# Stick-breaking attention: suffix sums accumulated into the score banks, with retimed per-head work

A Trainium2 kernel in Tile, reviewed for correctness before it was run.

## The reference

~~~python
import math
import jax, jax.numpy as jnp
from jax import lax
import numpy as np
D_MODEL = 2048
BATCH = 1
SEQ = 512
DEPTH = 1
N_META = 16
ATTN_WIDTH = D_MODEL // 2
CONV_WIDTH = D_MODEL - ATTN_WIDTH
HEAD_DIM = 128
N_ATTN_HEADS = ATTN_WIDTH // HEAD_DIM
CONV_K = 3
D_FF = -(-(8 * D_MODEL) // (3 * 256)) * 256
Q_BLOCK = 128
IN_COLS = 3 * ATTN_WIDTH + 3 * CONV_WIDTH
EPS = 1e-6
kernel_name = "hymba_stickbreak_shortconv_swiglu"
def _rmsnorm(x, g):
    xf = x.astype(jnp.float32)
    y = xf * lax.rsqrt(jnp.mean(xf * xf, axis=-1, keepdims=True) + EPS)
    return (y * g.astype(jnp.float32)).astype(x.dtype)
def _stick_breaking_block(q_blk, k_ctx, v_ctx, q_start):
    nq = q_blk.shape[1]
    nk = k_ctx.shape[1]
    z = jnp.einsum('bqhd,bkhd->bhqk', q_blk.astype(jnp.float32),
                   k_ctx.astype(jnp.float32)) / math.sqrt(HEAD_DIM)
    qpos = q_start + jnp.arange(nq)
    kpos = jnp.arange(nk)
    causal = kpos[None, :] < qpos[:, None]
    log_beta = jax.nn.log_sigmoid(z)
    log_keep = jnp.where(causal, jax.nn.log_sigmoid(-z), 0.0)
    log_pass = lax.cumsum(log_keep, axis=3, reverse=True) - log_keep
    w = jnp.where(causal, jnp.exp(log_beta + log_pass), 0.0)
    o = jnp.einsum('bhqk,bkhd->bqhd', w, v_ctx.astype(jnp.float32))
    return o.astype(q_blk.dtype)
def _stick_breaking_attention(q, k, v):
    bounds = [(0, N_META)] + [(N_META + i * Q_BLOCK, N_META + (i + 1) * Q_BLOCK)
                              for i in range(SEQ // Q_BLOCK)]
    outs = [_stick_breaking_block(q[:, s:e], k[:, :e], v[:, :e], s) for s, e in bounds]
    return jnp.concatenate(outs, axis=1)
def _causal_dwconv(u, w):
    rhs = w[:, None, :].astype(u.dtype)
    return lax.conv_general_dilated(
        u, rhs, window_strides=(1,), padding=[(CONV_K - 1, 0)],
        dimension_numbers=('NWC', 'WIO', 'NWC'), feature_group_count=u.shape[-1])
def setup_inputs(seed: int = 0) -> dict:
    key = jax.random.key(seed)
    ks = jax.random.split(key, 16)
    f32 = jnp.float32
    def gain(k, shape):
        return 1.0 + 0.02 * jax.random.normal(k, shape, f32)
    return {
        "x": jax.random.normal(ks[0], (BATCH, SEQ, D_MODEL), f32),
        "meta_tokens": jax.random.normal(ks[1], (N_META, D_MODEL), f32),
        "g_mix": gain(ks[2], (DEPTH, D_MODEL)),
        "w_in": jax.random.normal(ks[3], (DEPTH, D_MODEL, IN_COLS), f32) * D_MODEL ** -0.5,
        "g_q": gain(ks[4], (DEPTH, HEAD_DIM)),
        "g_k": gain(ks[5], (DEPTH, HEAD_DIM)),
        "conv_w": jax.random.normal(ks[6], (DEPTH, CONV_K, CONV_WIDTH), f32) * CONV_K ** -0.5,
        "g_attn_out": gain(ks[7], (DEPTH, ATTN_WIDTH)),
        "g_conv_out": gain(ks[8], (DEPTH, CONV_WIDTH)),
        "w_out": jax.random.normal(ks[9], (DEPTH, D_MODEL, D_MODEL), f32) * D_MODEL ** -0.5,
        "g_ffn": gain(ks[10], (DEPTH, D_MODEL)),
        "w_gate": jax.random.normal(ks[11], (DEPTH, D_MODEL, D_FF), f32) * D_MODEL ** -0.5,
        "w_up": jax.random.normal(ks[12], (DEPTH, D_MODEL, D_FF), f32) * D_MODEL ** -0.5,
        "w_down": jax.random.normal(ks[13], (DEPTH, D_FF, D_MODEL), f32) * D_FF ** -0.5,
    }
def reference(x, meta_tokens, g_mix, w_in, g_q, g_k, conv_w, g_attn_out, g_conv_out,
              w_out, g_ffn, w_gate, w_up, w_down):
    b = x.shape[0]
    meta = jnp.broadcast_to(meta_tokens.astype(x.dtype)[None], (b, N_META, D_MODEL))
    h = jnp.concatenate([meta, x], axis=1)
    L = h.shape[1]
    for l in range(DEPTH):
        n = _rmsnorm(h, g_mix[l])
        p = n @ w_in[l]
        q, k, v, gb, gc, u = jnp.split(
            p, np.cumsum([ATTN_WIDTH, ATTN_WIDTH, ATTN_WIDTH, CONV_WIDTH, CONV_WIDTH]), axis=-1)
        q = _rmsnorm(q.reshape(b, L, N_ATTN_HEADS, HEAD_DIM), g_q[l])
        k = _rmsnorm(k.reshape(b, L, N_ATTN_HEADS, HEAD_DIM), g_k[l])
        v = v.reshape(b, L, N_ATTN_HEADS, HEAD_DIM)
        o_attn = _stick_breaking_attention(q, k, v).reshape(b, L, ATTN_WIDTH)
        o_conv = gb * _causal_dwconv(gc * u, conv_w[l])
        o = jnp.concatenate([_rmsnorm(o_attn, g_attn_out[l]),
                             _rmsnorm(o_conv, g_conv_out[l])], axis=-1)
        h = h + o @ w_out[l]
        n2 = _rmsnorm(h, g_ffn[l])
        h = h + (jax.nn.silu(n2 @ w_gate[l]) * (n2 @ w_up[l])) @ w_down[l]
    return h[:, N_META:]
_drawn_inputs = setup_inputs
def setup_inputs(seed=0):
    import zlib
    import numpy as np
    out = dict(_drawn_inputs(seed))
    spreads = {}
    factors = {'g_q': 8.0, 'g_k': 8.0, 'g_attn_out': 5.297, 'g_conv_out': 5.618, 'g_ffn': 5.113}
    for name, (base, spread) in spreads.items():
        noise = np.random.default_rng([zlib.crc32(name.encode()), seed]).standard_normal(out[name].shape)
        drawn = base * np.exp(spread * noise) if base else spread * noise
        out[name] = __import__('jax').numpy.asarray(drawn.astype(out[name].dtype))
    for name, factor in factors.items():
        out[name] = (out[name] * factor).astype(out[name].dtype)
    return out
~~~

## The kernel before

This version passed the check below.

Parts that the change does not touch are left out, as marked.

~~~python
import math
from contextlib import ExitStack
import concourse.bass as bass
import concourse.tile as tile
from concourse import mybir
from concourse.masks import make_identity
from concourse._compat import with_exitstack
F32 = mybir.dt.float32
F32R = mybir.dt.float32r
AF = mybir.ActivationFunctionType
ALU = mybir.AluOpType
PSUM = bass.MemoryType.PSUM
P = 128
D = 2048
SEQ = 512
META = 16
L = META + SEQ
HEADS = 8
FF = 5632
KT = D // P
FT = FF // P
CHUNKS = (4, 6, 6, 6)
T2 = SEQ // 2
EPS = 1e-6
Q0 = [0, 112, 240, 368, 496]
@with_exitstack
def hybrid_layer(ctx: ExitStack, tc: tile.TileContext, xT, w_in, w_out, w_gu, w_down, vecs, out):
    nc = tc.nc
    ve, sc, gp, pe = nc.vector, nc.scalar, nc.gpsimd, nc.tensor
    def open_pool(name, bufs=1, **kw):
        return tc.alloc_tile_pool(name=name, bufs=bufs, reuse_waits="tile", **kw)
    keep = ctx.enter_context(tc.tile_pool(name="keep", bufs=1))
# ... lines 33 to 35 left out
    rpool = open_pool("rpool", side="right")
    const = open_pool("const", side="right")
    tmp = open_pool("tmp", side="right")
    pp = open_pool("pp", 2, space=PSUM)
    sm = open_pool("sm", 4, space=PSUM)
    n_tmp = [0]
    def t512(cols=SEQ, tag="t", bufs=6):
        n_tmp[0] += 1
        return tmp.tile([P, cols], F32, tag=tag, bufs=bufs, name=f"tmp{n_tmp[0]}")
    def small(name):
        return sm.tile([P, 512], F32, tag="sm", name=name)
    vec = keep.tile([P, 75], F32, name="vec")
    nc.sync.dma_start(vec, vecs)
    sc.preload_act_table_set("natural_log_exp_and_others")
    g_mix, g_ffn = vec[:, 0:16], vec[:, 16:32]
    g_att, g_cnv = vec[:, 32:40], vec[:, 40:48]
    g_q, g_k = vec[:, 48:49], vec[:, 49:50]
    cw = vec[:, 50:74]
    ones = const.tile([P, P], F32, name="ones")
    ve.memset(ones, 1.0)
    one = const.tile([P, 1], F32, name="one")
    ve.memset(one, 1.0)
    warm = small("warm")
    for i in range(10):
        pe.matmul(warm[:, :P], ones, ones, start=True, stop=True)
    ident = const.tile([P, P], F32, name="ident")
    make_identity(nc, ident)
    later = const.tile([P, P], F32, name="later")
    gp.affine_select(
        out=later, in_=ones, pattern=[[-1, P]], compare_op=ALU.is_gt, fill=0.0, base=0,
        channel_multiplier=1,
    )
    carry = const.tile([P, P], F32R, name="carry")
    ve.tensor_copy(carry, later)
    ve.tensor_copy(carry[0:1, :], ones[0:1, :])
    ones_r = keep.tile([P, P], F32R, name="ones_r")
    ve.tensor_copy(ones_r, ones)
    later_r = const.tile([P, P], F32R, name="later_r")
    ve.tensor_copy(later_r, later)
    gq_s = const.tile([P, 1], F32, name="gq_s")
    ve.tensor_scalar(gq_s, g_q, 1.0 / math.sqrt(P), None, ALU.mult)
    acc_h = hpool.tile([P, SEQ], F32, name="acc_h")
    hpool.tile([P, 24], F32, name="pad_h")
    sw_in = sw.tile([P, 6 * 8 * P], F32, name="sw_in")
    sw_split = sw.tile([P, 6 * 8 * P], F32R, name="sw_split")
    def w_place(t, n, i):
        return t[:, i * n * P : (i + 1) * n * P]
    FIRST = ((0, 2), (2, 4), (4, 8), (8, 12), (12, 16))
    CB = 2
    OUT_TILES = [k + 8 * half for k in range(8) for half in (1, 0)]
    groups_w = [
        [w_in[c, b] for c in (16, *(c + j for j in range(1, HEADS) for c in (8, 0, 16)), 32, 40, *range(24, 24 + CB)) for b in range(2)],
        [w_out[OUT_TILES[2 * i + t], b] for i in range(KT // 2) for t, b in (((0, 0), (1, 0), (0, 1), (1, 1)) if not i else ((0, 0), (0, 1), (1, 0), (1, 1)))],
    ]
    assert all(len(g) % 4 == 0 for g in groups_w)
    pairs = []
    for j in range(1, HEADS):
        pairs.append((8, [w_in[c + j, b] for b in range(2) for c in (32, 40)]))
        if j >= CB and j % 2:
            pairs.append((8, [w_in[c, b] for b in range(2) for c in (23 + j, 24 + j)]))
    CONV = len(pairs)
# ... lines 97 to 111 left out
    QUADS = ("11", "12", "22", "21")
    SIX = CONV + FT + KT // 4
# ... lines 114 to 118 left out
    pieces += [("pair", i, s) for i in range(CONV, len(pairs)) for s in range(7)]
    quads, sums, split_w, used, wide, raws = {}, {}, [], [0], {}, []
    S_AHEAD = 2
    def load_first(i):
        _, a, b = pieces[i]
        at = w_place(sw_in, 8, 2 + (i + 1) % 2 * 2 + a // 8)
        raws.append(at[:, a % 8 * P : (a % 8 + b - a) * P])
        src = w_in[i % 2 * -8 + 8, a // 8][:, a % 8 * P : (a % 8 + b - a) * P]
        tc.keep_in_program_order(nc.sync.dma_start(raws[i], src))
# ... lines 128 to 130 left out
    def load_quad(i, q):
        if i < len(pairs):
            n, srcs = pairs[i]
            quads[i, q] = quad_place(i, q)
            src, dst = srcs[("11", "12", "21", "22").index(q)], quads[i, q]
            if len(src.shape) == 3:
                dst = dst.rearrange("p (t c) -> p t c", t=2)
            nc.sync.dma_start(dst, src)
    def load_wide(g, i):
        if i < len(groups_w[g]):
# ... lines 141 to 143 left out
    def load_next(i, q):
# ... lines 145 to 151 left out
        else:
            load_quad(i + 1 + (m + 2) // 4, QUADS[(m + 2) % 4])
    def split_quad(src, n, half=None):
        if half is None:
            at = (len(split_w) + 1) % (S_AHEAD + 1) * 16 * P
            hi, lo = (sw_split[:, at + i * n * P : at + (i + 1) * n * P] for i in range(2))
        else:
            at = half * 8 * P
            hi, lo = (sw_split[:, at + i * 4 * P : at + (i * 4 + n) * P] for i in range(2))
        sc.copy(hi, src)
        ve.tensor_tensor(lo, src, hi.bitcast(F32), ALU.subtract)
        split_w.append((hi, lo))
    def add_quads(i, name, a, b):
        n = pairs[i][0]
        sums[name] = w_place(sw_in, n, (4 if n == 8 else 6) + ((name == "t3") ^ i % 2))
        return ve.tensor_tensor(sums[name], a, b, ALU.add)
    def add_t3(i, b):
        t3 = add_quads(i, "t3", b["12"], b["22"])
# ... lines 170 to 172 left out
    def add_last(i, b):
        ve.tensor_tensor(sums["t2"], sums["t2"], b["21"], ALU.add)
        load_next(i, "21")
    FIRST_ORDER = (5, 0, 1, 2, 3, 4, 6)
    def prepare():
        kind, i, s = pieces[len(split_w)]
        with tc.high_priority():
            if kind == "first":
                at = len(split_w)
                split_quad(raws[at], s - i, at % 6)
                if at + 1 == n_first:
                    for i in (2, 3):
                        tc.keep_in_program_order(load_wide(0, i))
# ... lines 186 to 200 left out
            elif s == 1:
                split_quad(sums["t1"], n)
                sums["t2"] = sums["t1"]
                ve.tensor_tensor(sums["t2"], sums["t2"], b["22"], ALU.add)
                if not swapped:
                    add_t3(i, b)
            elif s == 2:
                split_quad(sums["t2"], n)
                if swapped:
                    add_t3(i, b)
# ... lines 211 to 213 left out
            elif s == 4:
                split_quad(sums["t3"], n)
            elif s == 5:
                split_quad(b["21"], n)
                if not swapped:
                    add_last(i, b)
            else:
                if swapped:
                    add_last(i, b)
                split_quad(sums["t2"], n)
                if i + 1 == SIX:
                    load_quad(SIX + 1, QUADS[1])
    def next_w():
        ahead = max(min(n_first, used[0] + 6), used[0] + 1 + S_AHEAD)
        if used[0] < n_first:
            ahead = min(ahead, n_first + 1)
        while len(split_w) < min(len(pieces), ahead):
            if n_first < len(split_w) <= n_first + S_AHEAD:
                with tc.issue_after(read_q0[3].ins):
                    prepare()
            else:
# ... lines 235 to 237 left out
    waiting = []
    def after(k_tiles, work):
        waiting.append([k_tiles, work])
    def tick():
# ... lines 242 to 247 left out
    def product_steps(parts, acts, n):
        k, last = 0, n - 1
        while k <= last:
            hi, lo = next_w()
            ws = [(hi[:, a : a + P], lo[:, a : a + P]) for a in range(0, hi.shape[-1], P)]
            for n_part, (ps, a, b) in enumerate(parts):
                for i, (wh, wl) in enumerate(ws):
                    ah, al = acts[k + i]
                    pe.matmul(ps, wh, ah[:, a:b], start=k + i == 0, stop=False)
                    pe.matmul(ps, wh, al[:, a:b], start=False, stop=False)
                    pe.matmul(ps, wl, ah[:, a:b], start=False, stop=k + i == last)
                    if (n_part * len(ws) + i + 1) % len(parts) == 0:
                        tick()
            k += len(ws)
            yield
    def product(parts, acts):
        for _ in product_steps(parts, acts, len(acts)):
            pass
    def split(hi, lo, src, eng=ve):
        return sc.copy(hi, src), eng.tensor_tensor(lo, src, hi.bitcast(F32), ALU.subtract)
    def rsqrt(dst, v, n, y=None, t=None, eng=ve, times=None):
        y = t512(n, "r", 3) if y is None else y
        t = t512(n, "r", 3) if t is None else t
        sc.activation(y[:, :n], v, AF.Ln)
        sc.activation(y[:, :n], y[:, :n], AF.Exp, scale=-0.5)
        sc.activation(t[:, :n], y[:, :n], AF.Square)
        if times is not None:
            eng.tensor_tensor(y[:, :n], y[:, :n], times, ALU.mult)
        eng.scalar_tensor_tensor(t[:, :n], t[:, :n], -0.5, v, ALU.mult, ALU.mult)
        eng.scalar_tensor_tensor(dst, t[:, :n], 1.5, y[:, :n], ALU.add, ALU.mult)
    def square_sum(acc, src, first, s=None, eng=gp):
        if first:
            sc.activation(acc, src, AF.Square)
        else:
            s = t512(src.shape[-1], "r", 3)[:, : src.shape[-1]] if s is None else s
            sc.activation(s, src, AF.Square)
            eng.tensor_tensor(acc, acc, s, ALU.add)
    dram = ctx.enter_context(tc.tile_pool(name="dram", bufs=1, space=bass.MemoryType.DRAM))
    accp = open_pool("accp")
    xpool = open_pool("xpool", KT, side="right")
    H = L // 2
    n_tiles = [npool.tile([P, 2, L + 48], F32R, name=f"n{k}")[:, :, 40:] for k in range(KT)]
    n_parts = [[t[:, part] for part in range(2)] for t in n_tiles]
    npool.tile([P, 52], F32, name="pad_n")
    n_hl = []
    accs = [rpool.tile([P, L], F32, name=f"acc_x{i}") for i in range(2)]
    acc = accs[0]
    ms, r, eps_r2, r2 = accs[1], rpool.tile([P, L], F32, name="r"), accs[1], acc
    def x_scale():
        ve.tensor_tensor(acc, acc, accs[1], ALU.add)
        for a in (0, H):
            ps = small(f"ssx{a}")
            pe.matmul(ps[:, :H], ones, acc[:, a : a + H], start=True, stop=True)
            ve.tensor_scalar(ms[:, a : a + H], ps[:, :H], 1.0 / D, EPS, ALU.mult, ALU.add)
        rsqrt(r, ms, L)
        gp.tensor_scalar(eps_r2, ms, EPS, 0.0, ALU.mult, ALU.add)
        gp.tensor_tensor(r2, r, r, ALU.mult)
    xts = []
    def load_x(k):
        xts.append(xpool.tile([P, L], F32, tag="xt", name=f"xt{k}"))
        nc.sync.dma_start(xts[k], xT[k])
    def split_x(k):
        nh, nl = (t[:, :L] for t in n_parts[k])
        g = g_mix[:, k : k + 1]
        sc.activation(nh, xts[k], AF.Copy, scale=g)
        ve.scalar_tensor_tensor(nl, xts[k], g, nh.bitcast(F32), ALU.mult, ALU.subtract)
        n_hl.append((nh, nl))
    def square_x(k):
        if k < 2:
            sc.activation(accs[k], xts[k], AF.Square)
        else:
            s = t512(L, "r", 3)
            sc.activation(s, xts[k], AF.Square)
            ve.tensor_tensor(accs[k % 2], accs[k % 2], s, ALU.add)
    def flat(ps):
        return ps.rearrange("p a b -> p (a b)")[:, T2 : T2 + L]
# ... lines 324 to 327 left out
    def read_qk(ps, g, cols):
        raw = t512(L, "e", 2)[:, :cols]
        s = t512(L, "e2", 2)[:, :cols]
        sc.activation(s, ps, AF.Square)
        last = sc.activation(raw, ps, AF.Copy, scale=g)
        return raw, s, cols, last
    pk0 = pp.tile([P, 2, 512], F32, tag="pp", name="pk0")
    pq0 = pp.tile([P, 2, 512], F32, tag="pp", name="pq0")
# ... lines 336 to 339 left out
    for a, b in FIRST:
# ... lines 341 to 344 left out
        for k in range(max(a, 1), b):
            load_x(k)
    with tc.high_priority(1 << 20):
        for i in range(2):
            tc.keep_in_program_order(load_wide(0, i))
# ... lines 350 to 355 left out
    for k in range(6):
        square_x(k)
    with tc.issue_after(read_k0[3].ins):
        for k in range(6, KT):
            square_x(k)
    after(16, x_scale)
    xpool.release()
    apool = open_pool("apool", side="right")
    kns = [apool.tile([P, 640], F32, name=f"kn{i}") for i in range(1)]
    for t in kns:
        gp.memset(t[:, L:640], 0.0)
    for tag, n in (("kh", 384), ("kl", 384), ("sh", L), ("sl", L), ("qn", SEQ), ("qh", SEQ), ("ql", SEQ), ("bh", 288), ("bl", 288), ("sp", 1344)):
        apool.tile([P, n], F32 if tag in ("qn", "sp") else F32R, tag=tag, name=f"first_{tag}")
    accp.tile([P, 48], F32, name="pad_acc")
    acc_c = accp.tile([P, SEQ], F32, name="acc_c")
    acc_a = accp.tile([P, SEQ], F32, name="acc_a")
    stpool = open_pool("stpool")
    N = T2 + 2
    C0 = META - 2
    mix_dram = dram.tile([P, 4, 8, 2 * N], F32R, name="mix_dram")
    MIX_AT = (1, 2, 0, 3)
    xpool2 = open_pool("xpool2")
    oa_dram = [dram.tile([P, 2, SEQ], F32R, name=f"oa_dram{h}") for h in range(HEADS)]
    def stage(name):
        return stpool.tile([P, 4 * N], F32R, tag="st_o", bufs=2, name=name)
    xs = {}
    def load_mix(k):
        xs[k] = xpool2.tile([P, 4, N], F32, tag="x", name=f"x_mix{k}")
        for m in range(4):
            at = C0 + m % 2 * T2
            tc.keep_in_program_order(nc.sync.dma_start(xs[k][:, m], xT[k + m // 2 * 8][:, at : at + N]))
    def mix_x(k):
        x = xs[k]
        for i in range(2):
            sc.activation(x[:, 2 * i : 2 * i + 2], x[:, 2 * i : 2 * i + 2], AF.Copy, scale=g_mix[:, k + 8 * i : k + 8 * i + 1])
        a0, a1, b0, b1 = (x[:, m] for m in range(4))
        ve.tensor_tensor(b1, b1, a1, ALU.subtract)
        ve.tensor_tensor(a1, a0, a1, ALU.subtract)
        ve.scalar_tensor_tensor(a0, b1, -1.0, a0, ALU.mult, ALU.subtract)
        ve.scalar_tensor_tensor(b0, a0, -1.0, b0, ALU.mult, ALU.subtract)
        for m in (2, 0):
            st = stage(f"st_x{k}_{m}").rearrange("p (a b n) -> p a b n", a=2, b=2)
            split(st[:, :, 0], st[:, :, 1], x[:, m : m + 2])
            gp.dma_start(mix_dram[:, 2 - m : 4 - m, k], st.rearrange("p a b n -> p a (b n)"))
    def qk_norm(read, dst, parts_of, name, then=None):
        raw, s, cols = read[:3]
        sh = apool.tile([P, L], F32R, tag="sh", name=f"sh_{name}")[:, :cols]
        sl = apool.tile([P, L], F32R, tag="sl", name=f"sl_{name}")[:, :cols]
        cuts = [(0, cols)] if cols == SEQ else [(0, T2), (T2, L)]
        split(sh, sl, s)
        def finish():
            v = t512(L, "v", 2)[:, :cols]
            for a, b in cuts:
                q = small(f"ss_{name}{a}")[:, : b - a]
                pe.matmul(q, ones_r, sh[:, a:b], start=True, stop=False)
                pe.matmul(q, ones_r, sl[:, a:b], start=False, stop=True)
                ve.scalar_tensor_tensor(
                    v[:, a:b], q, 1.0 / P, eps_r2[:, L - cols + a : L - cols + b], ALU.mult, ALU.add
                )
            rsqrt(dst, v, cols, times=raw)
            hi, lo, n = parts_of
            last = split(hi, lo, dst[:, :n])
            if then:
                with tc.issue_after(last[0].ins), tc.issue_after(last[1].ins):
                    then()
        return finish
    SEG = [(0, 512), (512, 912), (912, 1344)]
    def head(h):
        if h:
            pk = pp.tile([P, 2, 512], F32, tag="pp", name=f"pk{h}")
            product(parts_of_all(pk), n_hl)
        read = read_qk(flat(pk), g_k, L) if h else read_k0
        kn = kns[0]
        kh = apool.tile([P, 384], F32R, tag="kh", name=f"kh{h}")
        kl = apool.tile([P, 384], F32R, tag="kl", name=f"kl{h}")
        after(8 if h else 19, qk_norm(read, kn[:, :L], (kh, kl, 384), f"k{h}"))
        if h:
            load_mix(h - 1)
            pq = pp.tile([P, 2, 512], F32, tag="pp", name=f"pq{h}")
            product([(pq[:, 0, :], META, L)], n_hl)
        read = read_qk(pq[:, 0, :], gq_s, SEQ) if h else read_q0
        qn = apool.tile([P, SEQ], F32, tag="qn", name=f"qn{h}")
        qh = apool.tile([P, SEQ], F32R, tag="qh", name=f"qh{h}")
        ql = apool.tile([P, SEQ], F32R, tag="ql", name=f"ql{h}")
        after(9 if h else 22, qk_norm(read, qn, (qh, ql, SEQ), f"q{h}", (lambda: mix_x(h - 1)) if h else None))
        pv = pp.tile([P, 2, 512], F32, tag="pp", name=f"pv{h}")
        product(parts_of_all(pv), n_hl)
        vt = t512(L, "e", 2)
        with tc.high_priority(0 if h else 1 << 20):
            ve.tensor_tensor(vt[:, :L], flat(pv), r, ALU.mult)
        after(6 if h else 15, lambda: attend(h, kn, kh, kl, qn, qh, ql, vt))
    def attend(h, kn, kh, kl, qn, qh, ql, vt):
        ta, tb = small(f"va{h}"), small(f"vb{h}")
        for b in range(4):
            pe.transpose(ta[:, b * P : (b + 1) * P], vt[:, b * P : (b + 1) * P], ident)
        pe.transpose(tb[:16, :P], vt[:, 512:L], ident)
        vh = apool.tile([P, 384], F32R, tag="vh", name=f"vh{h}")
        vl = apool.tile([P, 384], F32R, tag="vl", name=f"vl{h}")
        v32 = apool.tile([P, 256], F32, tag="v32", name=f"v32{h}")
        split(vh, vl, ta[:, :384])
        ve.tensor_copy(v32[:, :P], ta[:, 384:512])
        ve.tensor_copy(v32[:16, P:], tb[:16, :P])
        zs = []
        for b in range(3):
            z = small(f"z{h}_{b}")
            kk, q0 = slice(b * P, (b + 1) * P), Q0[b]
            n = SEQ - q0
            pe.matmul(z[:, :n], kh[:, kk], qh[:, q0:], start=True, stop=False)
            pe.matmul(z[:, :n], kh[:, kk], ql[:, q0:], start=False, stop=False)
            pe.matmul(z[:, :n], kl[:, kk], qh[:, q0:], start=False, stop=True)
            zs.append(z)
        z = zs[2]
        pe.matmul(z[:, 272:416], kn[:, 384:512], qn[:, 368:], start=True, stop=True)
        pe.matmul(z[:, 416:432], kn[:, 512:640], qn[:, 496:], start=True, stop=True)
        lw = apool.tile([P, 1344], F32, tag="lw", name=f"lw{h}")
        sp = apool.tile([P, 1344], F32, tag="sp", name=f"sp{h}")
        lb = apool.tile([P, 1344], F32, tag="lb", name=f"lb{h}")
        def causal(t, s):
            regions = {0: [(0, 112, 16)], 1: [(0, P, 0)], 2: [(0, P, 0), (272, 400, 0), (416, 432, 0)]}
            for a, b, base in regions[s]:
                v = t[:, SEG[s][0] + a : SEG[s][0] + b]
                gp.affine_select(
                    out=v, in_=v, pattern=[[1, b - a]], compare_op=ALU.is_gt, fill=0.0,
                    base=base, channel_multiplier=-1,
                )
        hl, ws = [None] * 3, [None] * 3
        for s in (2, 1, 0):
            a, b = SEG[s]
            z = zs[s][:, : b - a]
            sc.activation(lw[:, a:b], z, AF.Abs)
            sc.activation(lw[:, a:b], lw[:, a:b], AF.Exp, scale=-1.0)
            sc.activation(lw[:, a:b], lw[:, a:b], AF.Ln, bias=one[:, 0:1])
            ve.scalar_tensor_tensor(sp[:, a:b], z, 0.0, lw[:, a:b], ALU.max, ALU.add)
            ve.scalar_tensor_tensor(lb[:, a:b], z, 0.0, lw[:, a:b], ALU.min, ALU.subtract)
            causal(sp, s)
            th = apool.tile([P, b - a], F32R, tag=f"th{s}", name=f"sph{h}_{s}")
            tl = apool.tile([P, b - a], F32R, tag=f"tl{s}", name=f"spl{h}_{s}")
            split(th, tl, sp[:, a:b])
            hl[s] = (th, tl)
            if s == 2:
                late = lw[:, a : a + 288]
                ve.tensor_copy(late[:, :P], sp[:, 1184:1312])
                ve.tensor_tensor(late[:, P:144], sp[:, 1312:1328], sp[:, 1328:1344], ALU.add)
                gp.memset(late[:, 144:272], 0.0)
                ve.tensor_copy(late[:, 272:], sp[:, 1328:1344])
                bh = apool.tile([P, 288], F32R, tag="bh", name=f"bh{h}")
                bl = apool.tile([P, 288], F32R, tag="bl", name=f"bl{h}")
                split(bh, bl, late)
            else:
                gp.memset(lw[0:1, a : a + Q0[s + 1] - Q0[s]], 0.0)
        def sums(s):
            a, b = SEG[s]
            th, tl = hl[s]
            c = small(f"c{h}_{s}")
            if s == 2:
                pe.matmul(c[:, :432], later_r, th, start=True, stop=False)
                pe.matmul(c[:, :432], later_r, tl, start=False, stop=False)
                pe.matmul(c[:, P:416], ones_r, bh, start=False, stop=False)
                pe.matmul(c[:, P:416], ones_r, bl, start=False, stop=True)
            else:
                pe.matmul(c[:, : b - a], carry, th, start=True, stop=False)
                pe.matmul(c[:, : b - a], carry, tl, start=False, stop=True)
            if s:
                n, (a0, b0) = SEQ - Q0[s], SEG[s - 1]
                th, tl = hl[s - 1]
                ve.tensor_tensor(lw[0:1, b0 - n : b0], c[0:1, :n], sp[0:1, a : a + n], ALU.add)
                split(th[0:1, :], tl[0:1, :], lw[0:1, a0:b0])
                after(6, lambda: sums(s - 1))
            ve.tensor_tensor(lb[:, a:b], lb[:, a:b], c[:, : b - a], ALU.subtract)
            sc.activation(lw[:, a:b], lb[:, a:b], AF.Exp)
            causal(lw, s)
            n = (512, 400, 272)[s]
            th = apool.tile([P, b - a], F32R, tag=f"th{s}", name=f"wh{h}_{s}")
            tl = apool.tile([P, b - a], F32R, tag=f"tl{s}", name=f"wl{h}_{s}")
            split(th[:, :n], tl[:, :n], lw[:, a : a + n])
            ws[s] = (th[:, :n], tl[:, :n])
            if s == 0:
                after(11, lambda: mix(ws))
        def mix(ws):
            o = small(f"o{h}")
            for b in range(3):
                kk, q0 = slice(b * P, (b + 1) * P), Q0[b]
                th, tl = ws[b]
                pe.matmul(o[:, q0:], vh[:, kk], th, start=b == 0, stop=False)
                pe.matmul(o[:, q0:], vh[:, kk], tl, start=False, stop=False)
                pe.matmul(o[:, q0:], vl[:, kk], th, start=False, stop=False)
            pe.matmul(o[:, Q0[3] :], v32[:, :P], lw[:, 1184:1328], start=False, stop=False)
            pe.matmul(o[:, Q0[4] :], v32[:16, P:], lw[:16, 1328:1344], start=False, stop=True)
            g = g_att[:, h : h + 1]
            st = stage(f"st_o{h}")[:, : 2 * SEQ].rearrange("p (a b) -> p a b", a=2)
            sc.activation(st[:, 0], o, AF.Copy, scale=g)
            ve.scalar_tensor_tensor(st[:, 1], o, g, st[:, 0].bitcast(F32), ALU.mult, ALU.subtract)
            square_sum(acc_a, o, h == 0)
            gp.dma_start(oa_dram[h], st)
        after(14, lambda: sums(2))
    for h in range(HEADS):
        head(h)
    def token_scale(acc, dst, count, name, work, eng=ve, in_order=False):
        sh, sl, v, y, t = work
        split(sh, sl, acc, eng)
        ps = small(f"ss_{name}")
        first_sum = pe.matmul(ps, ones_r, sh, start=True, stop=False)
        if in_order:
            tc.keep_in_program_order(first_sum)
        pe.matmul(ps, ones_r, sl, start=False, stop=True)
        ve.tensor_scalar(v, ps, 1.0 / count, EPS, ALU.mult, ALU.add)
        rsqrt(dst, v, SEQ, y, t, eng)
    def cu_product(name):
        ps = pp.tile([P, 2, 512], F32, tag="pp", name=name)
        product([(ps[:, t, :N], C0 + t * T2, C0 + t * T2 + N) for t in range(2)], n_hl)
        return ps
    def conv3(y, cu, j):
        sc.activation(y, cu[:, :SEQ], AF.Copy, scale=cw[:, 3 * j : 3 * j + 1])
        for t in (1, 2):
            ve.scalar_tensor_tensor(y, cu[:, t : t + SEQ], cw[:, 3 * j + t : 3 * j + t + 1], y, ALU.mult, ALU.add)
    def gated(p, j, y, gb, s):
        ve.tensor_tensor(p, y, gb, ALU.mult)
        square_sum(acc_c, p, j == 0, s, ve)
        sc.activation(p, p, AF.Copy, scale=g_cnv[:, j : j + 1])
    load_mix(7)
    after(19, lambda: mix_x(7))
    pc = cu_product("pc0")
    cu0 = t512(L, "e", 2)[:, : SEQ + 2]
# ... lines 579 to 585 left out
    pb = pp.tile([P, 2, 512], F32, tag="pp", name="pb0")
# ... lines 587 to 594 left out
    def oc_slot(i, dt, name):
        return ocpool.tile([P, SEQ], dt, tag=f"oc{i}", name=name)
    OC_ORDER = (0, 1, 2, 3, 4, 5, 7, 6)
    ocf = {0: oc_slot(0, F32, "p0")}
    gated(ocf[0], 0, y0, gb0, t512(L, "r", 3)[:, :SEQ])
    tmp.release()
    const.release()
    mixp = open_pool("mixp")
    mixed = [[mixp.tile([P, 4, 2, N], F32R, name=f"mixed{i}_{m}") for m in range(2)] for i in (1, 2, 3)]
    for i, t in enumerate(mixed):
        for m in range(2):
            with tc.high_priority(1 << 20):
                gp.dma_start(t[m].rearrange("p k a n -> p k (a n)"), mix_dram[:, MIX_AT[i], 4 * m : 4 * m + 4])
    ctmp = open_pool("ctmp", side="right")
    def raw_block(kh, th, a=0, n=N):
        at = C0 + th * T2 + a
        return lambda part, k: n_parts[k + 8 * kh][part][:, at : at + n]
    def mixed_block(t, a=0, n=N):
        return lambda part, k: t[k // 4][:, k % 4, part, a : a + n]
    def last_block(a=0, n=N):
        return lambda part, k: n_parts[k][part][:, C0 + N + a : C0 + N + a + n]
    def conv_acts(a=0, n=N):
        return [
# ... lines 618 to 623 left out
    CN = SEQ + 2
    gb1 = oc_slot(7, F32, "gb1")
    pb = pp.tile([P, 2, 512], F32, tag="pp", name="pb1")
# ... lines 627 to 632 left out
    for k in range(8):
        tc.keep_in_program_order(gp.dma_start(n_tiles[k][:, :, C0 + N : C0 + 2 * N], mix_dram[:, MIX_AT[3], k].rearrange("p (a n) -> p a n", a=2)))
    sides_c = ctmp.tile([P, 3, N], F32, name="sides_c")
    def wide_product(ps, acts):
        hi, lo = next_w()
        for n, (k, ah, al) in enumerate(acts):
            kk = slice(k * P, (k + 1) * P)
            pe.matmul(ps, hi[:, kk], ah, start=n == 0, stop=False)
            pe.matmul(ps, hi[:, kk], al, start=False, stop=False)
            pe.matmul(ps, lo[:, kk], ah, start=False, stop=n == 7)
            tick()
    def block_product(ps, act, start):
        hi, lo = next_w()
        i = pieces[used[0] - 1][1]
        m = max(1, ps.shape[-1] // T2)
        cols = ps.shape[-1] // m
        n = pairs[i][0] // m
        for j in range(m):
            p, skip = ps[:, j * cols : (j + 1) * cols], m > 1 or not start
            for k in range(n):
                kk = slice((j * n + k) * P, (j * n + k + 1) * P)
                ah, al = act(0, k), act(1, k)
                pe.matmul(p, hi[:, kk], ah, start=start and j == k == 0, stop=False, skip_group_check=skip)
                pe.matmul(p, hi[:, kk], al, start=False, stop=False, skip_group_check=skip)
                pe.matmul(p, lo[:, kk], ah, start=False, stop=k == n - 1, skip_group_check=skip)
    def pair_product(acts, cols, out2, side, fourth=None):
        i = pieces[used[0]][1]
        def bank(name):
            return xyz.tile([P, 512], F32, tag=name, name=f"{name}{i}")[:, :cols]
# ... lines 662 to 664 left out
        if first:
            block_product(y, acts[5], True)
        block_product(x, acts[0], True)
        sc.copy(p1, x)
        block_product(z, acts[1], True)
        sc.copy(p5, z)
        block_product(x, acts[2], False)
        sc.copy(u2, x)
        block_product(z, acts[3], False)
        ve.scalar_tensor_tensor(out2[0], z, -1.0, u2, ALU.mult, ALU.subtract)
        if fourth:
            fourth()
        block_product(x, acts[4], False)
        ve.scalar_tensor_tensor(out2[1], x, -1.0, p5, ALU.mult, ALU.subtract)
        if not first:
            block_product(y, acts[5], True)
        return y, lambda: (block_product(x, acts[6], False), x)[1]
    def conv_pair(j):
        u = ctmp.tile([P, CN], F32, tag="cu", bufs=2, name=f"cu{j}")
        y, last = pair_product(conv_acts(), N, [u[:, t * T2 : t * T2 + N] for t in range(2)], [sides_c[:, t] for t in range(3)])
        ve.tensor_tensor(u, u, r2[:, C0:], ALU.mult)
        c = sides_c[:, 0, :T2]
        ve.tensor_tensor(c, y[:, :T2], c, ALU.add)
        ve.tensor_tensor(u[:, :T2], u[:, :T2], c, ALU.mult)
        x = last()
        ve.tensor_tensor(u[:, T2:], x, u[:, T2:], ALU.mult)
        ocf[j] = ctmp.tile([P, SEQ], F32, tag="work0", name="y6") if j == 6 else oc_slot(min(j, 6), F32, f"y{j}")
        conv3(ocf[j], u, j)
    def gate_pair(j):
        b1 = ctmp.tile([P, CN], F32, tag="cu", bufs=2, name=f"b{j}")[:, :SEQ]
        b0 = ctmp.tile([P, CN], F32, name=f"b{j - 1}", tag="b0")[:, :SEQ]
        y, last = pair_product(conv_acts(2, T2), T2, [b1[:, t * T2 : (t + 1) * T2] for t in range(2)], [sides_c[:, t, :T2] for t in range(3)])
        ve.tensor_tensor(b1, b1, r[:, META:], ALU.mult)
        gated(ocf[j], j, ocf[j], b1, b1)
        c = sides_c[:, 0, :T2]
        ve.tensor_tensor(c, y, c, ALU.add)
        ve.tensor_tensor(b0[:, :T2], c, r[:, META : META + T2], ALU.mult)
        x = last()
        ve.tensor_tensor(b0[:, T2:], x, r[:, META + T2 :], ALU.mult)
        gated(ocf[j - 1], j - 1, ocf[j - 1], b0, b0)
    def scale_a():
        w = [ctmp.tile([P, SEQ], F32, tag=f"work{i}", name=f"work_a{i}") for i in range(3)]
        token_scale(acc_a, acc_a, 1024, "a", (oc_slot(6, F32R, "acc_hi"), oc_slot(7, F32R, "acc_lo"), *w))
    for j in range(1, HEADS):
        conv_pair(j)
        if j == 1:
# ... lines 711 to 717 left out
    oa_all = [oapool.tile([P, 4, 2, SEQ], F32R, name=f"oa{i}") for i in range(2)]
    for h in range(HEADS):
        gp.dma_start(oa_all[h // 4][:, h % 4], oa_dram[h])
    oc_hi = oapool.tile([P, HEADS, SEQ], F32R, name="oc_hi")
# ... lines 722 to 732 left out
    def slots(pool, dt, m, n, name, **kw):
        c = 2 * m * n * T2
        t = pool.tile([P, c + 64], dt, name=name, **kw)
# ... lines 736 to 739 left out
    def pad(pool, n):
        pool.tile([P, n // 4], F32, name=f"pad_{pool.name}")
# ... lines 742 to 745 left out
    fx = {i: dram.tile([P, 2, 8, T2], F32R, name=f"fx{i}") for i in (4, 6)}
    def wide_tmp(tag, dt=F32, bufs=1):
        n_tmp[0] += 1
        return hbuf.tile([P, SEQ], dt, tag=tag, bufs=bufs, name=f"w{n_tmp[0]}")
# ... lines 750 to 757 left out
    def out_tile():
        i = len(ps_out)
        ps_out.append([xyz.tile([P, 512], F32, tag=t, name=f"po{i}{t}") for t in ("x", "z")])
# ... lines 761 to 766 left out
    for i, j in enumerate(OUT_TILES):
# ... lines 768 to 773 left out
        if i == KT - 2:
# ... lines 775 to 778 left out
            sides = fp.tile([P, 3 * T2], F32, name="sides")
# ... lines 780 to 798 left out
        if half == 1:
            src = hbuf.tile([P, 6, T2], F32, tag="src", name=f"src{k}")
# ... lines 801 to 841 left out
    hbuf.release()
    def ffn_pair(acts, c1, c2, fourth=None):
        cols = c1.shape[-1]
        side = [sides[:, n * T2 : n * T2 + cols] if cols == T2 or not n else c2[:, 2 - n] for n in range(3)]
# ... lines 846 to 850 left out
    def h_scale():
        w = apool.tile([P, 5, SEQ], F32R, tag="s5", name="work_r")
        a, b = apool.tile([P, 2, SEQ], F32, tag="odd", name="work_a"), apool.tile([P, SEQ], F32, tag="even", name="work_b")
# ... lines 854 to 856 left out
    fd = [[dram.tile([P, 2, n, T2], F32R, name=f"fd{c}_{s}") for s in range(7)] for c, n in enumerate(CHUNKS)]
    at = [(c, k) for c, n in enumerate(CHUNKS) for k in range(n)]
    def store_acts(blks, n, slots, kp):
        t = apool.tile([P, 2, n, T2], F32R, tag=f"s{n}", name=f"s{kp}_{n}")
# ... lines 861 to 868 left out
    def gate(f, g1, u1, x):
# ... lines 870 to 874 left out
        if f % 2 == 0:
            even[0] = even_f = apool.tile([P, 3, T2], F32, tag="even", name=f"even{f}")
# ... lines 877 to 879 left out
        else:
            even_f = even[0]
            odd = apool.tile([P, 5, T2], F32, tag="odd", name=f"odd{f}")
# ... lines 883 to 898 left out
    for f in range(FT):
        g1 = apool.tile([P, 2, T2], F32, tag="c1", name=f"g{f}")
        u1 = apool.tile([P, 2, T2], F32, tag="c2", name=f"u{f}")
# ... lines 902 to 911 left out
    d_first = first.tile([P, 4, SEQ], F32, name="d_first")
# ... lines 913 to 917 left out
    d = cpool.tile([P, 4, SEQ], F32, name="d")
# ... lines 919 to 982 left out
def kernel(**inputs):
# ... lines 984 to 1019 left out
    args = [nc.dram_tensor(n, v.shape, mybir.dt.from_np(v.dtype), kind="ExternalInput").ap() for n, v in arrays.items()]
    out = nc.dram_tensor("out_T", (KT, P, SEQ), F32, kind="ExternalOutput").ap()
# ... lines 1022 to 1027 left out
~~~

## The change

The log weight of a key equals its score minus the softplus sum over that key and all later causal keys. The change therefore adds those sums, with weights of -1, straight onto the scores already in PSUM and exponentiates the bank. This removes the `lb` tile, the separate `c` banks and the serial carry through partition 0, so the three segments can follow each other one tick apart. The freed SBUF holds separate weight tiles, and `mix_x` and the key normalisation move to points where the score banks are no longer held.

~~~diff
--- before.py
+++ after.py
@@ -59,20 +59,21 @@
     for i in range(10):
         pe.matmul(warm[:, :P], ones, ones, start=True, stop=True)
     ident = const.tile([P, P], F32, name="ident")
     make_identity(nc, ident)
-    later = const.tile([P, P], F32, name="later")
+    ones_r = keep.tile([P, P], F32R, name="ones_r")
+    ve.tensor_copy(ones_r, ones)
+    minus = const.tile([P, P], F32, name="minus")
+    ve.memset(minus, -1.0)
+    own = const.tile([P, P], F32, name="own")
     gp.affine_select(
-        out=later, in_=ones, pattern=[[-1, P]], compare_op=ALU.is_gt, fill=0.0, base=0,
+        out=own, in_=minus, pattern=[[-1, P]], compare_op=ALU.is_ge, fill=0.0, base=0,
         channel_multiplier=1,
     )
-    carry = const.tile([P, P], F32R, name="carry")
-    ve.tensor_copy(carry, later)
-    ve.tensor_copy(carry[0:1, :], ones[0:1, :])
-    ones_r = keep.tile([P, P], F32R, name="ones_r")
-    ve.tensor_copy(ones_r, ones)
-    later_r = const.tile([P, P], F32R, name="later_r")
-    ve.tensor_copy(later_r, later)
+    all_r = const.tile([P, P], F32R, name="all_r")
+    ve.tensor_copy(all_r, minus)
+    own_r = const.tile([P, P], F32R, name="own_r")
+    ve.tensor_copy(own_r, own)
     gq_s = const.tile([P, 1], F32, name="gq_s")
     ve.tensor_scalar(gq_s, g_q, 1.0 / math.sqrt(P), None, ALU.mult)
     acc_h = hpool.tile([P, SEQ], F32, name="acc_h")
     hpool.tile([P, 24], F32, name="pad_h")
@@ -396,9 +397,9 @@
         for m in (2, 0):
             st = stage(f"st_x{k}_{m}").rearrange("p (a b n) -> p a b n", a=2, b=2)
             split(st[:, :, 0], st[:, :, 1], x[:, m : m + 2])
             gp.dma_start(mix_dram[:, 2 - m : 4 - m, k], st.rearrange("p a b n -> p a (b n)"))
-    def qk_norm(read, dst, parts_of, name, then=None):
+    def qk_norm(read, dst, parts_of, name):
         raw, s, cols = read[:3]
         sh = apool.tile([P, L], F32R, tag="sh", name=f"sh_{name}")[:, :cols]
         sl = apool.tile([P, L], F32R, tag="sl", name=f"sl_{name}")[:, :cols]
         cuts = [(0, cols)] if cols == SEQ else [(0, T2), (T2, L)]
@@ -413,12 +414,9 @@
                     v[:, a:b], q, 1.0 / P, eps_r2[:, L - cols + a : L - cols + b], ALU.mult, ALU.add
                 )
             rsqrt(dst, v, cols, times=raw)
             hi, lo, n = parts_of
-            last = split(hi, lo, dst[:, :n])
-            if then:
-                with tc.issue_after(last[0].ins), tc.issue_after(last[1].ins):
-                    then()
+            split(hi, lo, dst[:, :n])
         return finish
     SEG = [(0, 512), (512, 912), (912, 1344)]
     def head(h):
         if h:
@@ -427,18 +425,18 @@
         read = read_qk(flat(pk), g_k, L) if h else read_k0
         kn = kns[0]
         kh = apool.tile([P, 384], F32R, tag="kh", name=f"kh{h}")
         kl = apool.tile([P, 384], F32R, tag="kl", name=f"kl{h}")
-        after(8 if h else 19, qk_norm(read, kn[:, :L], (kh, kl, 384), f"k{h}"))
+        after({0: 19, 1: 17}.get(h, 11), qk_norm(read, kn[:, :L], (kh, kl, 384), f"k{h}"))
         if h:
             load_mix(h - 1)
             pq = pp.tile([P, 2, 512], F32, tag="pp", name=f"pq{h}")
             product([(pq[:, 0, :], META, L)], n_hl)
         read = read_qk(pq[:, 0, :], gq_s, SEQ) if h else read_q0
         qn = apool.tile([P, SEQ], F32, tag="qn", name=f"qn{h}")
         qh = apool.tile([P, SEQ], F32R, tag="qh", name=f"qh{h}")
         ql = apool.tile([P, SEQ], F32R, tag="ql", name=f"ql{h}")
-        after(9 if h else 22, qk_norm(read, qn, (qh, ql, SEQ), f"q{h}", (lambda: mix_x(h - 1)) if h else None))
+        after(9 if h else 22, qk_norm(read, qn, (qh, ql, SEQ), f"q{h}"))
         pv = pp.tile([P, 2, 512], F32, tag="pp", name=f"pv{h}")
         product(parts_of_all(pv), n_hl)
         vt = t512(L, "e", 2)
         with tc.high_priority(0 if h else 1 << 20):
@@ -468,9 +466,8 @@
         pe.matmul(z[:, 272:416], kn[:, 384:512], qn[:, 368:], start=True, stop=True)
         pe.matmul(z[:, 416:432], kn[:, 512:640], qn[:, 496:], start=True, stop=True)
         lw = apool.tile([P, 1344], F32, tag="lw", name=f"lw{h}")
         sp = apool.tile([P, 1344], F32, tag="sp", name=f"sp{h}")
-        lb = apool.tile([P, 1344], F32, tag="lb", name=f"lb{h}")
         def causal(t, s):
             regions = {0: [(0, 112, 16)], 1: [(0, P, 0)], 2: [(0, P, 0), (272, 400, 0), (416, 432, 0)]}
             for a, b, base in regions[s]:
                 v = t[:, SEG[s][0] + a : SEG[s][0] + b]
@@ -478,16 +475,17 @@
                     out=v, in_=v, pattern=[[1, b - a]], compare_op=ALU.is_gt, fill=0.0,
                     base=base, channel_multiplier=-1,
                 )
         hl, ws = [None] * 3, [None] * 3
+        bh = apool.tile([P, 288], F32R, tag="bh", name=f"bh{h}")
+        bl = apool.tile([P, 288], F32R, tag="bl", name=f"bl{h}")
         for s in (2, 1, 0):
             a, b = SEG[s]
             z = zs[s][:, : b - a]
             sc.activation(lw[:, a:b], z, AF.Abs)
             sc.activation(lw[:, a:b], lw[:, a:b], AF.Exp, scale=-1.0)
             sc.activation(lw[:, a:b], lw[:, a:b], AF.Ln, bias=one[:, 0:1])
             ve.scalar_tensor_tensor(sp[:, a:b], z, 0.0, lw[:, a:b], ALU.max, ALU.add)
-            ve.scalar_tensor_tensor(lb[:, a:b], z, 0.0, lw[:, a:b], ALU.min, ALU.subtract)
             causal(sp, s)
             th = apool.tile([P, b - a], F32R, tag=f"th{s}", name=f"sph{h}_{s}")
             tl = apool.tile([P, b - a], F32R, tag=f"tl{s}", name=f"spl{h}_{s}")
             split(th, tl, sp[:, a:b])
@@ -497,40 +495,35 @@
                 ve.tensor_copy(late[:, :P], sp[:, 1184:1312])
                 ve.tensor_tensor(late[:, P:144], sp[:, 1312:1328], sp[:, 1328:1344], ALU.add)
                 gp.memset(late[:, 144:272], 0.0)
                 ve.tensor_copy(late[:, 272:], sp[:, 1328:1344])
-                bh = apool.tile([P, 288], F32R, tag="bh", name=f"bh{h}")
-                bl = apool.tile([P, 288], F32R, tag="bl", name=f"bl{h}")
                 split(bh, bl, late)
-            else:
-                gp.memset(lw[0:1, a : a + Q0[s + 1] - Q0[s]], 0.0)
         def sums(s):
             a, b = SEG[s]
-            th, tl = hl[s]
-            c = small(f"c{h}_{s}")
-            if s == 2:
-                pe.matmul(c[:, :432], later_r, th, start=True, stop=False)
-                pe.matmul(c[:, :432], later_r, tl, start=False, stop=False)
-                pe.matmul(c[:, P:416], ones_r, bh, start=False, stop=False)
-                pe.matmul(c[:, P:416], ones_r, bl, start=False, stop=True)
-            else:
-                pe.matmul(c[:, : b - a], carry, th, start=True, stop=False)
-                pe.matmul(c[:, : b - a], carry, tl, start=False, stop=True)
-            if s:
-                n, (a0, b0) = SEQ - Q0[s], SEG[s - 1]
-                th, tl = hl[s - 1]
-                ve.tensor_tensor(lw[0:1, b0 - n : b0], c[0:1, :n], sp[0:1, a : a + n], ALU.add)
-                split(th[0:1, :], tl[0:1, :], lw[0:1, a0:b0])
-                after(6, lambda: sums(s - 1))
-            ve.tensor_tensor(lb[:, a:b], lb[:, a:b], c[:, : b - a], ALU.subtract)
-            sc.activation(lw[:, a:b], lb[:, a:b], AF.Exp)
+            z = zs[s]
+            def take(w, act, at, n):
+                pe.matmul(z[:, at : at + n], w, act[:, :n], start=False, stop=False, skip_group_check=True)
+            n = (512, 400, 432)[s]
+            for t in hl[s]:
+                take(own_r, t, 0, n)
+            for later in range(s + 1, 3):
+                for t in hl[later]:
+                    take(all_r, t, Q0[later] - Q0[s], (512, 400, 272)[later])
+            last = 288 if s == 2 else 144
+            take(all_r, bh, Q0[3] - Q0[s], last)
+            pe.matmul(
+                z[:, Q0[3] - Q0[s] : Q0[3] - Q0[s] + last], all_r, bl[:, :last], start=False, stop=True, skip_group_check=True
+            )
+            sc.activation(lw[:, a:b], z[:, : b - a], AF.Exp)
             causal(lw, s)
             n = (512, 400, 272)[s]
-            th = apool.tile([P, b - a], F32R, tag=f"th{s}", name=f"wh{h}_{s}")
-            tl = apool.tile([P, b - a], F32R, tag=f"tl{s}", name=f"wl{h}_{s}")
-            split(th[:, :n], tl[:, :n], lw[:, a : a + n])
-            ws[s] = (th[:, :n], tl[:, :n])
-            if s == 0:
+            wh = apool.tile([P, n], F32R, tag=f"wh{s}" if s else "th0", name=f"wh{h}_{s}")
+            wl = apool.tile([P, n], F32R, tag=f"wl{s}" if s else "tl0", name=f"wl{h}_{s}")
+            split(wh, wl, lw[:, a : a + n])
+            ws[s] = (wh, wl)
+            if s:
+                after(1, lambda: sums(s - 1))
+            else:
                 after(11, lambda: mix(ws))
         def mix(ws):
             o = small(f"o{h}")
             for b in range(3):
@@ -542,12 +535,15 @@
             pe.matmul(o[:, Q0[3] :], v32[:, :P], lw[:, 1184:1328], start=False, stop=False)
             pe.matmul(o[:, Q0[4] :], v32[:16, P:], lw[:16, 1328:1344], start=False, stop=True)
             g = g_att[:, h : h + 1]
             st = stage(f"st_o{h}")[:, : 2 * SEQ].rearrange("p (a b) -> p a b", a=2)
-            sc.activation(st[:, 0], o, AF.Copy, scale=g)
-            ve.scalar_tensor_tensor(st[:, 1], o, g, st[:, 0].bitcast(F32), ALU.mult, ALU.subtract)
+            hi = sc.activation(st[:, 0], o, AF.Copy, scale=g)
+            lo = ve.scalar_tensor_tensor(st[:, 1], o, g, st[:, 0].bitcast(F32), ALU.mult, ALU.subtract)
             square_sum(acc_a, o, h == 0)
             gp.dma_start(oa_dram[h], st)
+            if h < HEADS - 1:
+                with tc.issue_after(hi.ins), tc.issue_after(lo.ins):
+                    mix_x(h)
         after(14, lambda: sums(2))
     for h in range(HEADS):
         head(h)
     def token_scale(acc, dst, count, name, work, eng=ve, in_order=False):
~~~

## The check

The check is the build for the chip, then a run in the instruction-level simulator with its race detector on. The run must end, and the outputs must be finite and agree with the reference within bounds. The ways it can end:

A. it passes
B. a data race: two accesses to the same memory (SBUF, PSUM or DRAM) that nothing orders, a PSUM bank conflict among them
C. a semaphore race: a wait that different increments can meet, or an increment or clear that is not ordered with a wait and can change what the wait sees
D. deadlock or hang: instructions wait on each other for ever, whether the build finds the cycle, the simulator stops, or the run times out
E. NaN or inf turns up in an output or on the way
F. wrong values: finite, but they differ from the reference by more than the check allows
G. a read of memory that was never written or still holds another tile's data, or an access out of bounds
H. the build refuses the kernel: no space, an operand or instruction that the hardware rules do not allow, or a check of the builder such as low-precision accumulation
I. the chip stops the program with an error

## The review, before the run

**Score bank of segment 2 (least trusted).** `z = small(...)` is `[P, 512]` F32, exactly one 2 KiB bank.

Three start matmuls go into `zs[2]`. The first is block 2, columns 0:272. Then come `pe.matmul(z[:, 272:416], kn[:, 384:512], ..., start=True, stop=True)` and `pe.matmul(z[:, 416:432], ..., start=True, stop=True)`.

The Trainium skill's page "PSUM — Partial Sum Buffer" says a start matmul clears the written bits of the whole bank in the quadrants it writes. The data stays. All these outputs cover 128 partitions, so after the third start only columns 416:432 have their bit set.

Before the change this did no harm, because the bank was only read afterwards. Now `sums(2)` resumes with `take(own_r, t, 0, 432)`, which uses `start=False`:
- The first such matmul (`th`) finds clear bits on 0:416 and overwrites the scores.
- It adds only on 416:432.
- The later matmuls add onto that.

The exponent for blocks 2 and 3 becomes minus the inclusive softplus sum, with z missing. `skip_group_check=True` silences the group check and does not restore the bits.

The kernel itself indicates that the simulator clears whole banks. `block_product` starts only at `j == k == 0` and relies on the second column half being overwritten in a reused bank.

**Size of the error.** With `g_q` and `g_k` scaled by 8, z has a spread near 64. A near key with z = -60 should get weight about 0 and now gets exp(-0) = 1. A key with z = +60 should take the stick and now gets about exp(-60). Queries 240 to 495 have their own diagonal block in the damaged columns, so the output differs grossly.

**Non-finite intermediates.** `lb` used `min(z, 0)`, so its exponent was never positive. The new `sc.activation(lw[:, a:b], z[:, : b - a], AF.Exp)` sees raw non-causal scores, whose `sp` was masked to 0. A z above 88.7 (about 8% of them) gives inf, even in the intact columns 416:432. `causal(lw, s)` then selects 0 over all of those positions, before `split` and `mix` read them. The outputs stay finite, but a per-instruction finite check would stop here first.

**Algebra and indices, safe.**
- `own` keeps -1 where p - j >= 0, an inclusive suffix as lhsT.
- Segment 1 takes segment 2 at 128:400. Segment 0 takes 112:512 and 240:512.
- `bh` lands at 128:416, 256:400 and 368:512. `late` holds block 3 plus 4, then zeros, then block 4.
- `z0` and `z1` each have a single start covering every column used, so they accumulate properly.

**PSUM slots, safe.** Three of the four `sm` banks are held from `attend` to `sums(0)`. For h >= 1, `attend` falls at tick 6 of the next head and the sums at 20, 21 and 22. The key norm falls at 16 + 11 = 27, mix at 33 and the query norm at 41. For head 0, counting from the start of `pv0`, `attend` is at 31, the sums at 45 to 47 and the key norm at 32 + 17 = 49. No other `small` tile falls inside the held window.

**SBUF reuse, safe.** `hl[1]` and `hl[2]` now live until `sums(0)`, and the weights use `wh1/wl1/wh2/wl2`. `wh0` takes tag `th0` after the last read of `hl[0]`. The next head's `attend` comes at tick 54.

**Space.** Dropping `lb` frees 1344 columns, and the new weight tags take 2 × (400 + 272) = 1344. `const` grows by one 128-column tile, 512 bytes per partition. The full layout is not shown, so a little doubt remains.

**Mixing, safe.** `mix_x(h)` runs inside head h's `mix`, after `load_mix(h)` at tick 16 of head h+1 and before the next load into the single `x` slot. Head 7 keeps its separate call.

**Ordering, safe.** PE writes and ScalarE or VectorE reads of each z bank go through tracked tiles. No manual semaphores are added.

Chances: A 0.07, B 0.02, C 0.01, D 0.03, E 0.22, F 0.59, G 0.02, H 0.03, I 0.01.

Forecast: F.

## The result

The version produced NaN or inf.

~~~text
NonfiniteError: dt.float32@z0_2_772_set:[[512, 128], [1, 432]]_acted has 12 nonfinite elements, 0.021701388888888888%
~~~

## Why

The line that produces the infinities is in `sums`: `sc.activation(lw[:, a:b], z[:, : b - a], AF.Exp)`. The tool names `z0_2`, head 0, segment 2, with 432 columns. Only two activations read that bank: the `Abs` in the first loop and this `Exp`. `Abs` of finite scores is finite and all 432 columns had been written, so the message fits the `Exp`.

Before the change the exponent came from `lb`, built with `ALU.min`: min(z, 0) minus a non-negative term. Subtracting the sums kept it at or below zero up to rounding, even at non-causal positions. The new exponent is the raw score minus the softplus sums. At a causal key the sum includes the key's own softplus, which is at least z. At a non-causal key, `causal(sp, s)` has already zeroed that softplus and those of all later keys in its column. The exponent there is z itself wherever the bank still holds the score. `causal(lw, s)` masks only after the `Exp`.

The gains of 8 on q and k give z a spread near 64, and fp32 exp overflows above about 88.7, which is about 8% of scores.

The count of 12 also bears on the second fault. `z[:, 272:416]` and `z[:, 416:432]` are each started with `start=True` in the bank that holds block 2. The Trainium skill's page "PSUM — Partial Sum Buffer" says a start clears the written bits of the whole bank in the quadrants written. After the last start, only 416:432 have their bits set. The first `take(own_r, t, 0, n)` therefore overwrites the scores in 0:416 and adds only in 416:432.

In 416:432 the live keys are partitions 0 to 15, because `kn` is zero from column L on. The non-causal positions number 16·17/2 = 136, and 8.3% of 136 is about 11. Had the scores survived everywhere, the two 128-wide diagonal triangles would add 2 × 8256 positions, for about 1,380 infinities. The reported 12 of 55,296 fits the overwritten bank.

No repair is shown. The smallest one the evidence supports has two parts, not run:

~~~python
# in sums, in place of the single Exp
ve.tensor_scalar(lw[:, a:b], z[:, : b - a], 0.0, None, ALU.min)
sc.activation(lw[:, a:b], lw[:, a:b], AF.Exp)
# in attend, both diagonal matmuls into zs[2]
start=False, stop=True, skip_group_check=True
~~~

The clamp should remove the message in all three segments. It changes a causal weight only by rounding, and non-causal positions are zeroed afterwards. Alone it would leave the scores missing from 0:416, so wrong values should follow. The `start=False` part lets the diagonal matmuls find clear bits, overwrite and set them, so the sums then add to scores everywhere. Alone it should raise the number of infinities.

The new tick counts, the move of `mix_x`, the `wh`/`wl` tags and the `own`/`all_r` constants have no part in this message.

The run stopped at the `Exp`, so it does not show where the 12 elements lie, whether the outputs would have missed the reference, or whether the repaired version passes.

## On a chip

The overwritten scores would do harm on a trn2: the Trainium skill's page "PSUM — Partial Sum Buffer" reports, as measured, that a second start makes later matmuls overwrite partial sums with no error, so the weights would be silently wrong. The infinities themselves sit at positions that `causal(lw, s)` replaces by zero before anything else reads them, so by the code they need not reach an output. Nothing shown says what value the chip's `Exp` returns for a finite score above 88.7 or whether it would stop.

## The review in hindsight

The review named the line, the 8% of scores above 88.7, and columns 416:432 as a place for the infinities, yet chose F with E at 0.22. Its sentence "The outputs stay finite, but a per-instruction finite check would stop here first." was right. The step that went wrong is the weight given to it: such a check was treated as unlikely, although E covers a non-finite value on the way as well as in an output.

One more multiplication would have settled how certain they were. There are 136 live non-causal positions in those columns, and at about 8% each that means some 11 infinities in the first head, with a chance of none near one in a hundred thousand if the scores are taken as independent. Segments 1 and 0 carry still larger unclamped triangles. The `Exp` also comes before any output exists to compare, so once an infinity counts at all, it comes first.

The reading of the written bits was right, and the count in the message supports it. By itself, the fault it ranked first would fail the check in the comparison of outputs, which the run never reached.

## What to carry to other kernels

When an exponent is rearranged algebraically, check its range at the positions a mask will discard, not only at those it keeps. A mask applied after the exp does not stop the exp from overflowing. When a PSUM bank that used to be only read is accumulated into later, list every start in that bank, because each one clears the written bits of all its columns in the quadrants it writes. When two faults are present, order them by the instruction at which each first becomes visible.
